# A change to a kernel

A Trainium2 kernel in raw Bass. Each change is traced through the code before it is run; then its result is given, and at the end why.

## The inputs

From the reference program:

~~~python
D_MODEL = 1024
BATCH = 1
SEQ = 256
DEPTH = 2
EPS = 1e-6
NEG_INF = -1e30
HEAD_DIM = 64
ATT_HEADS = 8
ATT_WIDTH = ATT_HEADS * HEAD_DIM
MOBA_BLOCK = 256
MOBA_TOPK = 3
MOBA_Q_CHUNK = 32
ROPE_THETA = 10000.0
CONV_WIDTH = 256
CONV_GROUPS = 4
CONV_KERNEL = 31
GLA_HEADS = 4
GLA_DK = 64
GLA_DV = 64
GLA_KWIDTH = GLA_HEADS * GLA_DK
GLA_VWIDTH = GLA_HEADS * GLA_DV
GLA_GATE_RANK = 16
GLA_TAU = 16.0
GLA_CHUNK = 64
MIX_WIDTH = ATT_WIDTH + CONV_WIDTH + GLA_VWIDTH
IN_WIDTH = 3 * ATT_WIDTH + 2 * CONV_WIDTH + 2 * GLA_KWIDTH + 2 * GLA_VWIDTH + GLA_GATE_RANK
D_FF = 2816
FFN_RES = 0.5
N_MOD = 9
DEPTH_2 = 4
N_MIXERS = 3
MEM_LEN = 256
DA_HEADS = 8
DA_QK_DIM = 64
DA_V_DIM = 2 * DA_QK_DIM
Q_BLOCK = 128
REL_BUCKETS = 32
REL_MAX_DIST = 128
HG_EXPAND = 128
HG_HEADS = D_MODEL // HG_EXPAND
HG_V_DIM = D_MODEL // HG_HEADS
HG_CHUNK = 64
SG_CHUNK = 128
SG_GROUPS = 8
SG_WIDTH = D_MODEL
SG_GROUP_DIM = SG_WIDTH // SG_GROUPS
CA_HEADS = 4
CA_HEAD_DIM = D_MODEL // CA_HEADS
def setup_inputs(seed=0):
    out = dict(first_inputs(seed))
    for name, value in second_inputs(seed + 1).items():
        if name != "x":
            out[name + "_2"] = value
    return out
def setup_inputs(seed=0):
    import zlib
    import numpy as np
    out = dict(_drawn_inputs(seed))
    spreads = {}
    factors = {'ffn1_norm': 2.807,
     'q_norm': 8.0,
     'k_norm': 8.0,
     'conv_b': 2.83,
     'conv_norm_g': 2.887,
     'conv_norm_b': 5.801,
     'gla_gate_b': 5.476,
     'gla_out_norm': 5.093,
     'ffn2_norm': 3.195,
     'norm_cross_2': 8.0,
     'norm_mem_2': 8.0,
     'norm_final_2': 2.819,
     'da_lk1_2': 3.573,
     'da_lk2_2': 6.297,
     'da_subln_2': 3.188,
     'hg_lower_bounds_2': 5.121,
     'hg_onorm_2': 6.033,
     'sg_vnorm_2': 8.0}
    for name, (base, spread) in spreads.items():
        noise = np.random.default_rng([zlib.crc32(name.encode()), seed]).standard_normal(out[name].shape)
        drawn = base * np.exp(spread * noise) if base else spread * noise
        out[name] = __import__('jax').numpy.asarray(drawn.astype(out[name].dtype))
    for name, factor in factors.items():
        out[name] = (out[name] * factor).astype(out[name].dtype)
    return out
~~~

## The kernel

This version passes the check below. Parts that the changes do not touch are left out, as marked.

~~~python
from contextlib import ExitStack
import numpy as np
import concourse.bass as bass
from concourse import mybir
F32 = mybir.dt.float32
F32R = mybir.dt.float32r
I32 = mybir.dt.int32
ALU = mybir.AluOpType
ACT = mybir.ActivationFunctionType
AX = mybir.AxisListType
P = 128
D = 1024
KT = D // P
S = 256
ST = S // P
DEPTH1 = 2
# ... lines 17 to 19 left out
HD = 64
EPS = 1e-6
NEG = -1e30
SLOTS = 4
UNIT = 2048
AHEAD = SLOTS - 1
N_MOD = 9
ADA_UNITS = N_MOD * D // 256
ADA_BUFS = 4
CONV_K = 31
TAU = 16.0
BUCKETS = 32
# ... lines 32 to 43 stand in the diff
        at, n = CONST[name]
        c[:a.shape[0], at:at + n] = a
# ... lines 46 to 49 left out
    rope = np.zeros((P, P))
# ... lines 51 to 81 left out
ROWS = {}
def _rows(tile, items):
    at = 0
    for name, n in items:
# ... lines 86 to 97 stand in the diff
                 pos=None, reads=None, modnorm=None, units=None, src=None, name=None, l=None, mixer=None,
                 uses=None, ada=None, last=None, gn=None, heads=None, masked=None, pairs=None, tree=None,
                 rope=None, j=None, layer=None, n=None, h=None, early=False, late=None, add=None, defer=None, turn=None, then=None):
        self.kind = kind
        self.i, self.gain, self.ready, self.bank = i, gain, ready, bank
        self.mod, self.source, self.free, self.pos = mod, source, free, pos
        self.reads, self.modnorm, self.units, self.src = reads, modnorm, units, src
        self.name, self.l, self.mixer, self.uses = name, l, mixer, uses
        self.ada, self.last, self.gn, self.heads = ada, last, gn, heads
        self.masked, self.pairs, self.tree, self.rope = masked, pairs, tree, rope
        self.j, self.layer, self.n, self.h, self.early, self.late = j, layer, n, h, early, late
        self.add, self.defer, self.turn, self.then = add, defer, turn, then
class Unit:
    def __init__(self, pos, slot, use, read, what, cols=256, token_major=False, bank=True):
        self.pos, self.slot, self.use, self.read, self.bank = pos, slot, use, read, bank
        self.what, self.cols, self.token_major = what, cols, token_major
class Plan:
    def __init__(self):
        self.stream = []
# ... lines 117 to 120 left out
    def unit(self, src, size, what, cols=256, token_major=False, bank=True):
# ... lines 122 to 135 left out
        st = Stage(kind="ffn", uses=list(self.uses), reads=list(self.reads), pos=len(self.stream))
        st.slots = [(s + i) % SLOTS for i in range(SLOTS)]
# ... lines 138 to 151 left out
def build(nc, a, out):
    ctx = ExitStack()
    with ctx:
        def sb(name, shape, dt=F32):
            return ctx.enter_context(nc.sbuf_tensor(name, shape, dt))
        def sem(name):
            return ctx.enter_context(nc.semaphore(name))
        raw = sb("raw", [P, SLOTS, UNIT])
# ... lines 160 to 167 left out
        glo = sb("glo", [P, 2, S], F32R)
        fhi = sb("fhi", [P, KT, S], F32R)
# ... lines 170 to 176 stand in the diff
        silu_c = sb("silu_c", [P, KT])
        taps = sb("taps", [P, DEPTH1, 2, CONV_K])
        rstd = sb("rstd", [P, 2, S])
        cs = sb("cs", [P, 2, S])
        gate_w = sb("gate_w", [P, DEPTH1, S])
        lower = sb("lower", [P, 2, KT])
        lam = sb("lam", [P, 16])
        stat = sb("stat", [P, 2, 16])
        W = sb("work", [P, 12860])
        ps = ctx.enter_context(nc.psum_tensor("ps", [P, 8, 512], F32))
        scratch = nc.dram_tensor("bias_rows", (P, 8, 384), F32, kind="Internal").ap()
        def const(name, rows=P):
            at, n = CONST[name]
            return con[0:rows, at:at + n]
        ident, ones, block = const("ident"), const("ones"), const("block")
        eps = const("eps")
        def col(name, i=0, n=1):
            tile, at = ROWS[name]
            return vec[:, VEC[tile] + at + i:VEC[tile] + at + i + n]
        def work(at, *dims):
            n = int(np.prod(dims))
            v = W[:, at:at + n]
            if len(dims) == 2:
                return v.rearrange("p (a b) -> p a b", a=dims[0])
            if len(dims) == 3:
                return v.rearrange("p (a b c) -> p a b c", a=dims[0], b=dims[1])
            return v
# ... lines 204 to 220 stand in the diff
        m_sq, m_rs = work(4608, 512), work(5120, 512)
        m_t, m_rope = work(5632, 2, 512), work(6656, 512)
# ... lines 223 to 241 left out
        hi_done = [sem(f"unit_hi{i}") for i in range(SLOTS)]
        lo_done = [sem(f"unit_lo{i}") for i in range(SLOTS)]
# ... lines 244 to 250 stand in the diff
            "ffn_hi ffn_lo ffn_scale x_new "
            "gn_sq gn_ss gn_ln gn_rs gn_out rope_mm rope_cos rope_done "
# ... lines 253 to 256 left out
        ada_landed = [sem(f"ada_landed{i}") for i in range(ADA_BUFS)]
        class Lane:
            def __init__(self, name, steps):
# ... lines 260 to 268 stand in the diff
        stages = plan.stages
        tally = dict.fromkeys("add defer norm modnorm ffn gn heads masked pairs tree rope project out diff".split(), 0)
# ... lines 271 to 274 left out
        def norm(name, i, ready, bank, mod=None, source=None):
            st = Stage(kind="norm", i=take("norm"), gain=(name, KT * i), ready=ready, bank=bank, mod=mod,
                       source=source, free=last_use[0], pos=len(plan.stream), reads=list(plan.reads),
                       modnorm=take("modnorm", mod is not None))
            stages.append(st)
            return st
        def project(name, units, src="h", l=0):
# ... lines 282 to 290 left out
        def ffn(w_in, w_out, mod=None, ada=None):
            st = plan.ffn(w_in, w_out)
            st.i, st.mod, st.ada = take("ffn"), mod, ada
            b = st.slots[1]
            last_use[0] = Unit(0, b, st.uses[b] + STEPS - 1, 0, None)
# ... lines 296 to 302 stand in the diff
            norm("ffn1_norm", l, ready, 2, mod=(l, 0))
            ready = ffn(a["ffn1_w_in"][l], a["ffn1_w_out"][l], mod=(l, 0), ada=((8, (4, 4) + 8 * (2,)), (52, 10 * (2,)))[l])
# ... lines 305 to 313 left out
            stages.append(Stage(kind="mix1", l=l, units=units, last=units[-1], gn=take("gn", 5), heads=take("heads", 8),
                                masked=take("masked", 8), pairs=take("pairs", 4), tree=take("tree"),
                                rope=take("rope", 4)))
# ... lines 317 to 319 left out
        for i in range(DEPTH2):
            wkv = a["ca_w_kv_2"][i]
            pos = len(plan.stream)
# ... lines 323 to 352 left out
            pos = len(plan.stream)
# ... lines 354 to 371 left out
        for st in stages:
# ... lines 373 to 376 left out
        for turn, st in enumerate(scaled_norms):
# ... lines 378 to 390 left out
        def split_ahead(split):
            at = [0]
            last = {}
            def ahead(pos, far=AHEAD):
                while at[0] < n_stream and at[0] <= pos + far:
                    s, use, _, size = plan.stream[at[0]]
                    if last.get(s, -1) >= max(pos, 0):
                        return
                    split(s, use, size)
                    last[s] = at[0]
                    at[0] += 1
            return ahead
        def tiles4(v, cols, keep=slice(None)):
            return v.rearrange("p (c t) -> p c t", t=cols)[:, keep, :]
        def ffn_pos(st, j):
            base = st.pos + 2 + 4 * (j - 1)
            return (st.pos, st.pos + 1, None, None) if j == 0 else (base, base + 1, base + 2, base + 3)
        def Lane_conv_s(l, k):
# ... lines 409 to 414 stand in the diff
            m = st.mixer
            if m.kind == "mix1":
# ... lines 417 to 428 left out
        def rows2(v):
            return v.rearrange("p (a b) -> p a b", a=2)
# ... lines 431 to 435 left out
        def _(sp):
            sent = [0]
            def load(semaphore, dst, src):
                sp.dma_start(dst, src).then_inc(semaphore, 16)
# ... lines 440 to 449 stand in the diff
                        sp.wait_ge(lo_done[s], use)
                    dst = raw[:, s, 0:size]
                    if size == D:
                        load(landed[s], dst, src)
                    else:
                        load(landed[s], dst.rearrange("p (k m) -> p k m", k=KT), src)
# ... lines 456 to 463 stand in the diff
                v = a[name]
                if len(v.shape) == 2:
                    v = v.rearrange("a b -> (a b)")
                return v.rearrange("(r c) -> r c", c=P)
# ... lines 468 to 485 stand in the diff
                    load(q["misc_in"], bias_rows[0:8, :], a["rel_bias_2"])
                    for n, name in enumerate(("da_lq1_2", "da_lk1_2", "da_lq2_2", "da_lk2_2")):
                        load(q["misc_in"], lam_in[:, n, :],
# ... lines 489 to 501 stand in the diff
                elif st.kind == "ffn":
                    stream(st.pos + 2)
                    if st.ada:
                        u, per = st.ada
                        stream(st.pos + 2 + 4)
                        if st.i:
                            sp.wait_ge(q["norm_lo"], 8 * (st.h + 1))
# ... lines 509 to 514 left out
                elif st.kind in ("project", "mix1", "out"):
                    if st.kind == "project" and st.name == "diff":
                        d = next(t for t in stages if t.kind == "diff" and t.units is st.units)
                        sp.wait_ge(q["ffn_lo"], STEPS * (3 + d.layer) + 1)
                        sp.wait_ge(q["bias_out"], 16)
# ... lines 520 to 527 left out
                elif st.kind == "final":
                    o = out.rearrange("o (t p) d -> p (o t) d", p=P)
                    for t in range(ST):
                        sp.wait_ge(q["final_c"], 4 * (t + 1))
                        load(q["out_done"], o[:, t:t + 1, :], tok[:, t:t + 1, :])
                    sp.wait_ge(q["out_done"], 16 * ST)
        @block_.gpsimd
        def _(pool):
            nc.gpsimd.memset(gate_w[96:128, :, :], 0.0).then_inc(q["pro_s"], 1)
            for s, use, _, size in plan.stream:
                if s in LO_ON_DVE:
                    continue
                pool.wait_ge(hi_done[s], use + 1)
                if use > 0:
                    pool.wait_ge(used[s], use)
                nc.gpsimd.tensor_tensor(wlo[:, s, 0:size], raw[:, s, 0:size], whi[:, s, 0:size].bitcast(F32),
                                        ALU.subtract).then_inc(lo_done[s], 1)
        @block_.scalar
        def _(act):
            f = nc.scalar.activation
            def round_hi(s, use, size):
                act.wait_ge(landed[s], 16 * (use + 1))
                if use > 0:
                    act.wait_ge(used[s], use)
# ... lines 552 to 577 stand in the diff
                i = st.i
                log_exp_tables()
                if 8 * i > 0:
                    act.wait_ge(q["norm_lo"], 8 * i)
                for p in range(4):
                    act.wait_ge(*st.ready[p])
                    if st.defer is not None:
# ... lines 585 to 593 stand in the diff
                f(rstd[:, 1, :], rstd[:, 0, :], ACT.Exp, scale=-0.5).then_inc(q["norm_rs"], 1)
                if st.source == "final" or st.defer is not None:
                    return
                if st.free and st.source is None:
                    act.wait_ge(used[st.free.slot], st.free.use + 1)
                hi = mhi if st.source == "mem" else hhi
                for k in range(KT):
                    act.wait_ge(q["norm_t"], 8 * st.turn + k + 1)
                    if st.mod is None:
                        f(hi[:, k, :], norm_x[:, k, :], ACT.Copy).then_inc(q["norm_hi"], 1)
                    else:
                        l, n = st.mod
                        at = 72 * l + 8 * (3 * n) + k
                        f(hi[:, k, :], norm_x[:, k, :], ACT.Identity, bias=mods[:, at:at + 1]).then_inc(q["norm_hi"], 1)
                if i:
                    ahead(st.pos)
            def ffn(st):
                A, B, _, O1 = st.slots
                for j in range(STEPS):
                    pa, pb, o0, o1 = ffn_pos(st, j)
                    ahead(pa)
                    if st.defer is not None:
                        act.wait_ge(read[A], st.reads[A] + j + 1)
                        f(silu_a, silu_a, ACT.Silu).then_inc(q["ffn_silu"], 1)
                    else:
# ... lines 619 to 621 left out
                        f(silu_a, ps[:, A, :], ACT.Silu).then_inc(read[A], 1)
# ... lines 623 to 626 left out
                    if st.defer is not None:
                        act.wait_ge(q["ffn_prod"], STEPS * st.defer + j + 1)
# ... lines 629 to 634 stand in the diff
                "c_k": (ACT.Copy, 1.0, lambda i: c_k), "c_q": (ACT.Copy, 0.125, lambda i: c_q),
# ... lines 636 to 835 left out
        def _(dve):
            v = nc.vector
            stt, tt, ts = v.scalar_tensor_tensor, v.tensor_tensor, v.tensor_scalar
            def take_lo(s, use, size):
                if s not in LO_ON_DVE:
                    return
                dve.wait_ge(hi_done[s], use + 1)
                if use > 0:
                    dve.wait_ge(used[s], use)
                tt(wlo[:, s, 0:size], raw[:, s, 0:size], whi[:, s, 0:size].bitcast(F32),
                   ALU.subtract).then_inc(lo_done[s], 1)
            ahead = split_ahead(take_lo)
# ... lines 848 to 858 stand in the diff
                v.memset(bias_cols[BUCKETS:BUCKETS + 1, :], NEG)
# ... lines 860 to 873 stand in the diff
                    pro(name + "_d", stt(dst, turns, -t1, angle, ALU.mult, ALU.add))
                    pro(name + "_e", stt(dst, turns, -t2, dst, ALU.mult, ALU.add))
                    pro(name + "_f", stt(dst, turns, -t3, dst, ALU.mult, ALU.add))
# ... lines 877 to 886 stand in the diff
                    m = ts(lam[:, j:j + 1], lam[:, j:j + 1], -LAM_INIT[j], None, ALU.add)
# ... lines 888 to 894 stand in the diff
                pro("mx_c", tt(lb[:, 0, :], lb[:, 0, :], bounds[:, 3, :], ALU.max))
                pro("mx_d", tt(lb[:, 4:8, :], bounds, lb[:, 0:1, :].broadcast_to([P, 4, KT]), ALU.subtract))
                dve.wait_ge(q["c_ready"], 5)
                pro("sum_a", tt(lb[:, 12, :], lb[:, 8, :], lb[:, 9, :], ALU.add))
                pro("sum_b", tt(lb[:, 12, :], lb[:, 12, :], lb[:, 10, :], ALU.add))
                pro("sum_c", tt(lb[:, 12, :], lb[:, 12, :], lb[:, 11, :], ALU.add))
                pro("inv", v.reciprocal(lb[:, 13, :], lb[:, 12, :]))
# ... lines 902 to 907 left out
            def ada_pair(u, s=0):
                for c in range(2):
                    dve.wait_ge(ada_landed[(u + c) % ADA_BUFS], 16 * ((u + c) // ADA_BUFS + 1))
                if reduced[s]:
                    dve.wait_ge(q["ada_red"], reduced[s])
                reduced[s] = u + 2
                for k in range(KT):
                    for c in range(2):
                        w, acc = ada_raw[:, (u + c) % ADA_BUFS, k, :], ada_acc[:, 2 * s + c, :]
# ... lines 917 to 923 stand in the diff
                dve.wait_ge(q["ada_red"], u1)
# ... lines 925 to 940 stand in the diff
                    if p > 1:
# ... lines 942 to 950 left out
            def norm(st):
                i = st.i
                if st.defer is not None:
                    low_of_x(st, 3)
                    add_up(st)
                    ahead(st.pos)
                    return
                add_up(st)
                if st.early:
                    ahead(st.pos)
                name, at = st.gain
                if st.mod is not None:
                    l, n = st.mod
                    sc = 72 * l + 8 * (3 * n + 1)
                    dve.wait_ge(q["norm_t"], 8 * st.turn)
                    stt(gain[:, :], mods[:, sc:sc + 8], 1.0, col(name, at, KT), ALU.add, ALU.mult)\
                        .then_inc(q["norm_gain"], 1)
                    dve.wait_ge(q["norm_gain"], st.modnorm + 1)
                dve.wait_ge(q["norm_rs"], i + 1)
                hi, lo = (mhi, mlo) if st.source == "mem" else (hhi, hlo)
                def low(k):
                    shift = 0.0
                    if st.mod is not None:
                        c = 72 * l + 24 * n + k
                        shift = mods[:, c:c + 1]
# ... lines 976 to 984 stand in the diff
                    return
                low(KT - 1)
                if i:
                    ahead(st.pos)
            def ffn(st):
                lo0 = STEPS * st.i
                A, B, _, O1 = st.slots
                for j in range(STEPS):
                    pa, pb, o0, o1 = ffn_pos(st, j)
                    ahead(pb if st.defer is None else pa)
                    if st.defer is not None:
# ... lines 996 to 1002 left out
                        tt(silu_a, rows2(ps[:, A, :]), root, ALU.mult).then_inc(read[A], 1)
# ... lines 1004 to 1006 left out
                        tt(product, rows2(ps[:, B, :]), root, ALU.mult).then_inc(read[B], 1)
# ... lines 1008 to 1013 left out
                        tt(glo[:, :, :], product, ghi[:, :, :].bitcast(F32), ALU.subtract).then_inc(q["ffn_lo"], 1)
# ... lines 1015 to 1019 left out
                    tt(product, silu_a, rows2(ps[:, B, :]), ALU.mult).then_inc(read[B], 1)
                    ahead(o1 if j else pb + 1, AHEAD if j < STEPS - 1 else 2)
                    dve.wait_ge(q["ffn_hi"], lo0 + j + 1)
                    tt(glo[:, :, :], product, ghi[:, :, :].bitcast(F32), ALU.subtract).then_inc(q["ffn_lo"], 1)
                    if st.ada and j < STEPS - 1:
# ... lines 1025 to 1030 stand in the diff
                    ada_columns(u0, u0 + sum(per), st.i + 2, O1)
                if st.mod:
# ... lines 1033 to 1036 left out
                    ts(scale_out[:, :], mods[:, c:c + 8], 0.5, None, ALU.mult).then_inc(q["ffn_scale"], 1)
# ... lines 1038 to 1052 left out
            def outp(st):
                for n, u in enumerate(st.units):
                    ahead(u.pos)
                    bank = out_bank(st, n)
# ... lines 1057 to 1132 left out
                m.then_inc(q["level_cp"], 1)
            def mix1(st):
# ... lines 1135 to 1140 stand in the diff
                            return
                        j, t = divmod(tap[0], 2)
# ... lines 1143 to 1151 left out
                def rope(b):
                    t = m_t[:, b % 2, :]
                    sin, cos = (cs[:, n:n + 1, :].broadcast_to([P, 2, S]) for n in (1, 0))
                    g = 2 * (st.rope + b)
                    dve.wait_ge(q["rope_mm"], st.rope + b + 1)
                    if st.rope + b > 0:
                        dve.wait_ge(q["rope_done"], st.rope + b)
                    tt(rows2(m_rope), rows2(ps[:, 6 + b % 2, :]), sin, ALU.mult).then_inc(q["rope_cos"], 1)
                    tt(rows2(t), rows2(t), cos, ALU.mult).then_inc(q["rope_cos"], 1)
# ... lines 1161 to 1193 left out
                causal = const("causal")
                gate_ready = 4 * l + 4
                def source(h, L):
# ... lines 1197 to 1292 left out
            def tree8(st):
                dve.wait_ge(q["mix_f"], MIX_F[0] + 16 + 4)
                def source(h, L):
# ... lines 1296 to 1371 left out
        def _(pe):
            mm = nc.tensor.matmul
            def turn(dst, src):
                n = src.shape[0]
                return nc.tensor.transpose(dst, src, ident[0:n, 0:n])
# ... lines 1377 to 1398 left out
            def unit(u, src, h, extra=()):
# ... lines 1400 to 1411 left out
                for m in range(u.cols // P if not u.token_major else ST):
                    for k in range(KT):
# ... lines 1414 to 1417 left out
                        if u.token_major:
# ... lines 1419 to 1421 left out
                            o = mm(dst, xl[:, k, c], th[:, k, :], start=False, stop=last)
                        else:
# ... lines 1424 to 1441 stand in the diff
                            k = 2 * p + kk
                            o = turn(ps[:, 4 + p, at:at + P], tok[:, t, P * k:P * k + P])
# ... lines 1444 to 1455 stand in the diff
                    turn(ps[:, 1, 32 * n:32 * n + CONV_K], conv_rows[0:CONV_K, n // 2, P * (n % 2):P * (n % 2) + P])
                turn(ps[0:BUCKETS, 1, 128:136], bias_rows[0:8, :]).then_inc(q["misc_turned"], 1)
                pe.wait_ge(*PRO.at(0, "cols"))
# ... lines 1459 to 1468 stand in the diff
                if st.bank < SLOTS:
                    if st.reads[st.bank] > 0:
                        pe.wait_ge(read[st.bank], st.reads[st.bank])
                if st.add is not None:
                    pe.wait_ge(q["norm_add"], 3 * st.add + 3)
                    for k in range(2):
                        o = mm(ps[:, st.bank, 0:S], ones, norm_x[:, k, :], start=k == 0, stop=k == 1)
                for p in range(4 if st.add is None else 0):
                    pe.wait_ge(q["norm_sq"], 4 * st.i + p + 1)
                    for k in (2 * p, 2 * p + 1):
                        o = mm(ps[:, st.bank, 0:S], ones, norm_x[:, k, :], start=k == 0, stop=k == KT - 1)
                o.then_inc(q["norm_ss"], 1)
# ... lines 1481 to 1549 left out
            def group_sum(g, bank, src, what):
                pe.wait_ge(q["gn_sq"], g + 1)
                mm(ps[:, bank, :], what, src, start=True, stop=True).then_inc(q["gn_ss"], 1)
            def level(st, L, Q, K, heads, dst, part):
# ... lines 1554 to 1566 left out
            def over_tokens(dst, V, cols, A):
                mm(dst[:, 0:S], V[:, 0, cols], A[:, 0:S], start=True, stop=False)
# ... lines 1569 to 1574 stand in the diff
                    if n == 2:
                        pe.wait_ge(*bank_read(us[1]))
# ... lines 1577 to 1589 left out
                pe.wait_ge(q["rope_done"], st.rope + 4)
# ... lines 1591 to 1634 left out
            def rope(st, b):
# ... lines 1636 to 1736 left out
            def outp(st):
                for n, u in enumerate(st.units):
# ... lines 1739 to 1742 left out
                    bank = out_bank(st, n)
# ... lines 1744 to 1778 left out
~~~

## The check

Each version is built for the chip and then run in the instruction-level simulator with its race detector on. The run must end, and the outputs must be finite and agree with the reference within bounds. A version can fail by a data race, a semaphore race, a deadlock, NaN or inf, wrong values, a read of memory that it has not written, or a refusal by the build. The simulator fills memory that was never written with NaN and refuses most reads of bytes that still belong to an earlier tile.

## Change 1, to the kernel above

~~~diff
--- before.py
+++ after.py
@@ -32,12 +32,13 @@
 LO_ON_DVE = (0, 1, 2, 3)
 CONST = {}
 _at = 0
-for _name, _n in (("ident", 128), ("ones", 128), ("block", 128), ("rope", 128), ("causal", 384),
-                  ("level", 7 * 128), ("tril", 128), ("freq", 1), ("eps", 1), ("one", 1), ("bucket", 384)):
+for _name, _n in (("ident", 128), ("ones", 128), ("freq", 1), ("eps", 1), ("one", 1), ("block", 128), ("rope", 128),
+                  ("causal", 384), ("level", 7 * 128), ("tril", 128), ("bucket", 384)):
     CONST[_name] = (_at, _n)
     _at += _n
 N_CONST = _at
 N_RESIDENT = CONST["bucket"][0]
+N_FIRST = CONST["block"][0]
 def shape_constants():
     c = np.zeros((P, N_CONST), np.float32)
     def put(name, a):
@@ -86,12 +87,11 @@
         ROWS[name] = (tile, at)
         at += n
     assert at <= P
-_rows(0, (("ffn1_norm", 16), ("mix_norm", 16), ("ffn2_norm", 16), ("c", 8), ("norm_mem_2", 8),
-          ("norm_final_2", 8), ("hg_lower_bounds_2", 32), ("sg_vnorm_2", 8), ("conv_b", 4),
+_rows(0, (("c", 8), ("ffn1_norm", 16), ("ada_b0", 72)))
+_rows(1, (("mix_norm", 16), ("ffn2_norm", 16), ("norm_mem_2", 8), ("norm_final_2", 8), ("hg_lower_bounds_2", 32), ("sg_vnorm_2", 8), ("conv_b", 4),
           ("conv_norm_g", 4), ("conv_norm_b", 4), ("gla_gate_b", 4)))
-_rows(1, (("norm_mix_2", 32), ("norm_cross_2", 32), ("norm_ffn_2", 32), ("da_subln_2", 2),
+_rows(2, (("norm_mix_2", 32), ("norm_cross_2", 32), ("norm_ffn_2", 32), ("da_subln_2", 2),
           ("hg_onorm_2", 1), ("q_norm", 2), ("k_norm", 2), ("gla_out_norm", 2)))
-_rows(2, (("ada_b0", 72),))
 _rows(3, (("ada_b1", 72),))
 class Stage:
     def __init__(self, kind, i=None, gain=None, ready=None, bank=None, mod=None, source=None, free=None,
@@ -170,7 +170,8 @@
         flo = sb("flo", [P, KT, S], F32R)
         con = sb("con", [P, N_RESIDENT])
         vec = sb("vec", [P, 380])
-        VEC = (0, 128, 236, 308)
+        VEC_COLS = (96, 104, 105, 72)
+        VEC = (0, 96, 200, 305)
         mods = sb("mods", [P, 2 * N_MOD * KT])
         gain = sb("gain", [P, KT])
         scale_out = sb("scale_out", [P, KT])
@@ -204,17 +205,17 @@
         norm_x = work(0, KT, S)
         silu_a, product = work(2048, 2, S), work(2560, 2, S)
         tok = work(2048, ST, D)
+        tok_mem, tok_x = (raw[:, n, :].rearrange("p (t d) -> p t d", t=ST) for n in range(2))
+        mem = raw[:, 2, :].rearrange("p (k s) -> p k s", k=KT)
         ada_acc, ada_raw = work(3584, 4, 256), work(4608, ADA_BUFS, KT, 256)
         rows = raw[:, 3, 0:512].rearrange("p (t c) -> p t c", t=4)
         conv_rows = raw[:, 3, 512:1024].rearrange("p (l c) -> p l c", l=DEPTH1)
         bucket = raw[:, 3, 1024:1408]
-        pos_i = raw[:, 3, 1408:1664].bitcast(I32)
-        bias_rows, bias_cols = raw[:, 3, 1664:1696], raw[:, 3, 1696:1704]
-        bias_vec = raw[:, 3, 1664:2048]
-        angle, turns, turned_sin, turned_cos = (raw[:, 2, 256 * n:256 * (n + 1)] for n in range(4))
-        bias_line = raw[:, 2, 1024:1408]
-        lb = raw[:, 2, 1408:1536].rearrange("p (n c) -> p n c", n=16)
-        lam_in = raw[:, 2, 1536:2048].rearrange("p (n c) -> p n c", n=4)
+        bias_line = raw[:, 3, 1408:1792]
+        bias_rows, bias_cols = raw[:, 3, 1792:1824], raw[:, 3, 1824:1832]
+        lam_in, lb = work(3072, 4, P), work(3072, 16, KT)
+        angle, turns = work(3072, S), work(3328, S)
+        pos_i, turned_sin, turned_cos = cs[:, 0, :].bitcast(I32), cs[:, 1, :], cs[:, 0, :]
         mq, mk, mv = work(0, 4, S), work(1024, 4, S), work(2048, ST, 512)
         m_s, m_pt = work(3072, 2, 384), work(3840, 2, 384)
         conv_h, conv_acc = work(11776, 2, S + CONV_K - 1), work(12348, 2, S)
@@ -244,7 +245,7 @@
         used = [sem(f"unit_used{i}") for i in range(SLOTS)]
         read = [sem(f"bank_read{i}") for i in range(SLOTS)]
         q = {n: sem(n) for n in (
-            "const_in mem_in token_in rows_in misc_in bias_out aux_in "
+            "const_in const_rest mem_in token_in rows_first rows_in misc_in bias_out aux_in "
             "rows_turned misc_turned bias_mm vec_copied tok_turned tok_copied pro_v pro_s c_ready "
             "ada_sum ada_red ada_col "
             "ffn_out ffn_silu ffn_prod norm_sq norm_add norm_ss norm_ln norm_rs norm_gain norm_t norm_hi norm_lo "
@@ -260,9 +261,10 @@
                 self.sem, self.steps = q[name], steps.split()
             def at(self, i, name):
                 return self.sem, i * len(self.steps) + self.steps.index(name) + 1
-        PRO = Lane("pro_v", "vec cols line pos ang sin_a sin_b sin_c sin_d sin_e sin_f sin cos_a cos_b cos_c "
-                   "cos_d cos_e cos_f cos_g cos lam_m lam_s lam_d lam cols_s mx_a mx_b mx_c mx_d sum_a sum_b sum_c "
+        PRO = Lane("pro_v", "vec vec_rest cols line cols_s lam_m lam_s pos ang sin_a sin_b sin_c sin_d sin_e sin_f sin cos_a cos_b "
+                   "cos_c cos_d cos_e cos_f cos_g cos lam_d lam mx_a mx_b mx_c mx_d sum_a sum_b sum_c "
                    "inv e0 e1 lb_a lb lb_rest")
+        FIRST_ROWS = ("c", "ffn1_norm", "ada_b0")
         LEVELS = 9
         LAM_INIT = [0.8 - 0.6 * float(np.exp(-0.3 * 3 * j)) for j in range(2)]
         plan = Plan()
@@ -296,7 +298,7 @@
             stages.append(st)
             return [(q["x_new"], 4 * st.i + p + 1) for p in range(4)]
         stages.append(Stage(kind="prologue"))
-        norm("norm_mem_2", 0, [(q["tok_copied"], p + 1) for p in range(4)], 4, source="mem")
+        norm("norm_mem_2", 0, [(q["tok_copied"], p + 1) for p in range(4)], 2, source="mem")
         stages.append(Stage(kind="start"))
         ready = [(q["tok_copied"], p + 5) for p in range(4)]
         for l in range(DEPTH1):
@@ -409,6 +411,9 @@
             return q["conv_s"], 4 * l + k
         def tree_base(n):
             return n
+        ADA_BY_PE = (4, 8)
+        def summed(u):
+            return 8 * (u if isinstance(u, int) and u <= ADA_BY_PE[0] else u - ADA_BY_PE[1] + ADA_BY_PE[0])
         SG_V = SG_T = 4
         MIX_F = (0, 20)
         def mixer_tile(st, k):
@@ -440,10 +445,9 @@
             def stream(upto):
                 while sent[0] < min(upto, n_stream):
                     s, use, src, size = plan.stream[sent[0]]
-                    if use == 0 and s >= 2:
-                        sp.wait_ge(*PRO.at(0, "lb_rest"))
-                        sp.wait_ge(q["bias_out"], 16)
-                        sp.wait_ge(q["c_ready"], 5)
+                    if use == 0:
+                        sp.wait_ge(*((q["tok_turned"], 4), (q["tok_turned"], 8), (q["norm_t"], 8),
+                                     (q["bias_out"], 16))[s])
                     if use > 0:
                         sp.wait_ge(hi_done[s], use)
                     if use > 0:
@@ -456,8 +460,10 @@
                     sent[0] += 1
             def ada(u):
                 l, w = divmod(u, ADA_UNITS)
-                if u >= ADA_BUFS:
-                    sp.wait_ge(q["ada_sum"], 8 * (2 * ((u - ADA_BUFS) // 2) + 2))
+                if ADA_BUFS + ADA_BY_PE[0] <= u < ADA_BUFS + ADA_BY_PE[1]:
+                    sp.wait_ge(q["ada_red"], u - ADA_BUFS + 1)
+                elif u >= ADA_BUFS:
+                    sp.wait_ge(q["ada_sum"], summed(2 * ((u - ADA_BUFS) // 2) + 2))
                 view = a["ada_w"][l].rearrange("(k p) m -> p k m", p=P)
                 load(ada_landed[u % ADA_BUFS], ada_raw[:, u % ADA_BUFS], view[:, :, 256 * w:256 * (w + 1)])
             def flat(name):
@@ -468,18 +474,26 @@
             for st in stages:
                 if st.kind == "prologue":
                     c = a["constants"]
-                    load(q["const_in"], con[:, :], c[:, 0:N_RESIDENT])
-                    load(q["mem_in"], tok, a["mem_2"].rearrange("o (t p) d -> p (o t) d", p=P))
-                    for name, (tile, at) in ROWS.items():
+                    load(q["const_in"], con[:, 0:N_FIRST], c[:, 0:N_FIRST])
+                    def row(semaphore, name):
+                        tile, at = ROWS[name]
                         if name in ("q_norm", "k_norm", "gla_out_norm"):
                             for half in (0, HD):
-                                load(q["rows_in"], rows[at:at + DEPTH1, tile, half:half + HD], a[name])
+                                load(semaphore, rows[at:at + DEPTH1, tile, half:half + HD], a[name])
                         elif name.startswith("ada_b"):
-                            load(q["rows_in"], rows[at:at + 72, tile, :],
+                            load(semaphore, rows[at:at + 72, tile, :],
                                  a["ada_b"][int(name[-1])].rearrange("(r c) -> r c", c=P))
                         else:
                             src = flat(name)
-                            load(q["rows_in"], rows[at:at + src.shape[0], tile, :], src)
+                            load(semaphore, rows[at:at + src.shape[0], tile, :], src)
+                    for name in FIRST_ROWS:
+                        row(q["rows_first"], name)
+                    load(q["mem_in"], tok_mem, a["mem_2"].rearrange("o (t p) d -> p (o t) d", p=P))
+                    for u in range(2):
+                        ada(u)
+                    for name in ROWS:
+                        if name not in FIRST_ROWS:
+                            row(q["rows_in"], name)
                     load(q["misc_in"], conv_rows[0:CONV_K], a["conv_w"].rearrange("l k c -> k l c"))
                     load(q["misc_in"], bucket[0:BUCKETS + 1, :], c[0:BUCKETS + 1, N_RESIDENT:N_CONST])
                     load(q["misc_in"], pos_i, a["positions"].partition_broadcast(P).rearrange("p a s -> p (a s)"))
@@ -489,13 +503,16 @@
                              a[name].partition_broadcast(P).rearrange("p a b -> p (a b)"))
                     sp.wait_ge(q["pro_s"], 1)
                     load(q["misc_in"], gate_w[112:128, :, :], a["gla_gate_w"].rearrange("l r c -> r l c"))
-                    for u in range(ADA_BUFS):
+                    for u in range(2, ADA_BUFS):
                         ada(u)
-                    sp.wait_ge(q["tok_turned"], 4)
-                    load(q["token_in"], tok, a["x"].rearrange("o (t p) d -> p (o t) d", p=P))
-                    for u in range(ADA_BUFS, 8):
+                    load(q["token_in"], tok_x, a["x"].rearrange("o (t p) d -> p (o t) d", p=P))
+                    for u in range(4, 6):
+                        ada(u)
+                    stream(1)
+                    for u in range(6, 8):
                         ada(u)
                     stream(2)
+                    load(q["const_rest"], con[:, N_FIRST:], c[:, N_FIRST:N_RESIDENT])
                     sp.wait_ge(*PRO.at(0, "line"))
                     load(q["bias_out"], scratch.rearrange("r h c -> h r c"),
                          bias_line[0:8, :].rearrange("h (o c) -> h o c", o=1).broadcast_to([8, P, 384]))
@@ -552,26 +569,20 @@
                 f(whi[:, s, 0:size], raw[:, s, 0:size], ACT.Copy).then_inc(hi_done[s], 1)
             ahead = split_ahead(round_hi)
             def prologue(st):
+                act.wait_ge(*PRO.at(0, "vec"))
+                f(silu_c[:, :], col("c", 0, KT), ACT.Silu).then_inc(q["c_ready"], 1)
                 for p in range(4):
                     act.wait_ge(q["tok_turned"], p + 1)
-                    f(x[:, 2 * p:2 * p + 2, :], ps[:, 4 + p, :], ACT.Copy).then_inc(q["tok_copied"], 1)
-                act.wait_ge(*PRO.at(0, "vec"))
-                f(silu_c[:, :], col("c", 0, KT), ACT.Silu).then_inc(q["c_ready"], 1)
+                    f(mem[:, 2 * p:2 * p + 2, :], ps[:, 4 + p, :], ACT.Copy).then_inc(q["tok_copied"], 1)
+            def rope_tables():
                 act.wait_ge(*PRO.at(0, "sin"))
                 f(cs[:, 1, :], turned_sin, ACT.Sin).then_inc(q["c_ready"], 1)
                 act.wait_ge(*PRO.at(0, "cos"))
                 f(cs[:, 0, :], turned_cos, ACT.Sin).then_inc(q["c_ready"], 1)
-                act.wait_ge(*PRO.at(0, "lam_s"))
-                f(lam[:, 8:12], lam[:, 4:8], ACT.Exp).then_inc(q["c_ready"], 1)
-                act.wait_ge(*PRO.at(0, "mx_d"))
-                f(lb[:, 8:12, :], lb[:, 4:8, :], ACT.Exp).then_inc(q["c_ready"], 1)
             def start(st):
                 for p in range(4):
                     act.wait_ge(q["tok_turned"], 4 + p + 1)
-                    act.wait_ge(q["norm_t"], 8)
-                    act.wait_ge(q["norm_sq"], 4)
                     f(x[:, 2 * p:2 * p + 2, :], ps[:, 4 + p, :], ACT.Copy).then_inc(q["tok_copied"], 1)
-                ahead(-1)
             def log_exp_tables():
                 nc.scalar.preload_act_table_set("natural_log_exp_and_others")
             def norm(st):
@@ -585,9 +596,12 @@
                         name, at = st.gain
                         for k in (2 * p, 2 * p + 1):
                             f(fhi[:, k, :], x[:, k, :], ACT.Copy, scale=col(name, at + k)).then_inc(q["norm_hi"], 1)
-                    f(norm_x[:, 2 * p:2 * p + 2, :], x[:, 2 * p:2 * p + 2, :], ACT.Square).then_inc(q["norm_sq"], 1)
+                    src = mem if st.source == "mem" else x
+                    f(norm_x[:, 2 * p:2 * p + 2, :], src[:, 2 * p:2 * p + 2, :], ACT.Square).then_inc(q["norm_sq"], 1)
                 if st.early or st.defer is not None:
                     ahead(st.pos)
+                if i == 1:
+                    ahead(-1, 1)
                 act.wait_ge(q["norm_ss"], i + 1)
                 f(rstd[:, 0, :], ps[:, st.bank, 0:S], ACT.Ln, bias=eps, scale=1.0 / D).then_inc(q["norm_ln"], 1)
                 act.wait_ge(q["norm_ln"], i + 1)
@@ -629,6 +643,13 @@
                     if st.uses[O1] + j > 0:
                         act.wait_ge(used[O1], st.uses[O1] + j)
                     f(ghi[:, :, :], product, ACT.Copy).then_inc(q["ffn_hi"], 1)
+                    if (st.i, j) == (0, 8):
+                        rope_tables()
+                    if (st.i, j) == (3, 1):
+                        f(lam[:, 8:12], lam[:, 4:8], ACT.Exp).then_inc(q["c_ready"], 1)
+                    if (st.i, j) == (3, 3):
+                        act.wait_ge(*PRO.at(0, "mx_d"))
+                        f(lb[:, 8:12, :], lb[:, 4:8, :], ACT.Exp).then_inc(q["c_ready"], 1)
                 ahead(ffn_pos(st, STEPS)[3] - 2, 2)
             COPIES = {
                 "c_r": (ACT.Silu, 1.0, lambda i: c_r), "c_g": (ACT.Copy, 1.0, lambda i: c_g),
@@ -848,11 +869,16 @@
             def pro(name, ins):
                 ins.then_inc(q["pro_v"], 1)
                 dve.wait_ge(*PRO.at(0, name))
-            def prologue(st):
+            def first_columns(st):
                 dve.wait_ge(q["rows_turned"], 1)
-                for t, n in enumerate((128, 105, 72, 72)):
-                    m = v.tensor_copy(vec[:, VEC[t]:VEC[t] + n], ps[:, 0, 128 * t:128 * t + n])
-                pro("vec", m)
+                pro("vec", v.tensor_copy(vec[:, 0:VEC_COLS[0]], ps[:, 0, 0:VEC_COLS[0]]))
+                dve.wait_ge(q["c_ready"], 1)
+                ada_pair(0, 0)
+            def other_columns(st):
+                dve.wait_ge(q["rows_turned"], 2)
+                for t in range(1, 4):
+                    m = v.tensor_copy(vec[:, VEC[t]:VEC[t] + VEC_COLS[t]], ps[:, 0, 128 * t:128 * t + VEC_COLS[t]])
+                pro("vec_rest", m)
                 dve.wait_ge(q["misc_turned"], 1)
                 for n in range(4):
                     v.tensor_copy(taps[:, n // 2, n % 2, :], ps[:, 1, 32 * n:32 * n + CONV_K])
@@ -860,14 +886,24 @@
                 pro("cols", v.tensor_copy(bias_cols[0:BUCKETS, :], ps[0:BUCKETS, 1, 128:136]))
                 dve.wait_ge(q["misc_turned"], 2)
                 pro("line", v.tensor_copy(bias_line[0:8, :], ps[0:8, 0, 0:384]))
-                pro("pos", v.tensor_copy(angle, pos_i))
-                pro("ang", ts(angle, angle, const("freq"), None, ALU.mult))
+                pro("cols_s", ts(lam[:, 14:16], col("q_norm", 0, 2), 0.125, None, ALU.mult))
+                tt(lam_in[:, 0, :], lam_in[:, 0, :], lam_in[:, 1, :], ALU.mult)
+                pro("lam_m", tt(lam_in[:, 2, :], lam_in[:, 2, :], lam_in[:, 3, :], ALU.mult))
+                v.tensor_reduce(lam[:, 4:6], rows2(lam_in[:, 0, :]), AX.X, ALU.add)
+                pro("lam_s", v.tensor_reduce(lam[:, 6:8], rows2(lam_in[:, 2, :]), AX.X, ALU.add))
+            def prologue(st):
+                first_columns(st)
+                other_columns(st)
+                ada_pair(2, 1)
+            def turned_angle(name, dst, shift):
                 turn = 2 * np.pi
                 t1 = 6.28125
                 t2 = float(np.float32(np.round((turn - t1) * 2 ** 22) / 2 ** 22))
                 t3 = float(turn - t1 - t2)
                 magic = 1.5 * 2 ** 23
-                for name, dst, shift in (("sin", turned_sin, 0.0), ("cos", turned_cos, 0.25)):
+                if not shift:
+                    pro("pos", v.tensor_copy(angle, pos_i))
+                    pro("ang", ts(angle, angle, const("freq"), None, ALU.mult))
                     pro(name + "_a", ts(turns, angle, 1.0 / turn, shift, ALU.mult, ALU.add))
                     pro(name + "_b", ts(turns, turns, magic, None, ALU.add))
                     pro(name + "_c", ts(turns, turns, magic, None, ALU.subtract))
@@ -877,10 +913,7 @@
                     if shift:
                         pro(name + "_g", ts(dst, dst, turn / 4, None, ALU.add))
                     pro(name, ts(dst, dst, 3.1415925, -3.1415925, ALU.min, ALU.max))
-                tt(lam_in[:, 0, :], lam_in[:, 0, :], lam_in[:, 1, :], ALU.mult)
-                pro("lam_m", tt(lam_in[:, 2, :], lam_in[:, 2, :], lam_in[:, 3, :], ALU.mult))
-                v.tensor_reduce(lam[:, 4:6], rows2(lam_in[:, 0, :]), AX.X, ALU.add)
-                pro("lam_s", v.tensor_reduce(lam[:, 6:8], rows2(lam_in[:, 2, :]), AX.X, ALU.add))
+            def lambdas():
                 dve.wait_ge(q["c_ready"], 4)
                 pro("lam_d", tt(lam[:, 0:2], lam[:, 10:12], lam[:, 8:10], ALU.subtract))
                 for j in range(2):
@@ -888,7 +921,7 @@
                 pro("lam", m)
                 for j in range(2):
                     ts(lam[:, 12 + j:13 + j], col("da_subln_2", j), 1.0 - LAM_INIT[j], None, ALU.mult)
-                pro("cols_s", ts(lam[:, 14:16], col("q_norm", 0, 2), 0.125, None, ALU.mult))
+            def lower_bounds():
                 bounds = col("hg_lower_bounds_2", 0, 32).rearrange("p (n k) -> p n k", n=4)
                 pro("mx_a", tt(lb[:, 0, :], bounds[:, 0, :], bounds[:, 1, :], ALU.max))
                 pro("mx_b", tt(lb[:, 0, :], lb[:, 0, :], bounds[:, 2, :], ALU.max))
@@ -917,7 +950,7 @@
                         if k == 0:
                             m = ts(acc, w, silu_c[:, 0:1], None, ALU.mult)
                         else:
-                            dve.wait_ge(q["ada_sum"], 8 * u + 2 * k + c - 1)
+                            dve.wait_ge(q["ada_sum"], summed(u) + 2 * k + c - 1)
                             m = stt(acc, w, silu_c[:, k:k + 1], acc, ALU.mult, ALU.add)
                         m.then_inc(q["ada_sum"], 1)
             def ada_columns(u0, u1, batch, bank):
@@ -925,16 +958,12 @@
                 for l in range(DEPTH1):
                     a0, a1 = max(2 * u0, 72 * l), min(2 * u1, 72 * (l + 1))
                     if a0 < a1:
-                        m = tt(mods[:, a0:a1], ps[:, bank, a0:a1], vec[:, VEC[2 + l] + a0 - 72 * l:VEC[2 + l] + a1 - 72 * l], ALU.add)
+                        m = tt(mods[:, a0:a1], ps[:, bank, a0:a1], col(f"ada_b{l}", a0 - 72 * l, a1 - a0), ALU.add)
                 m.then_inc(q["ada_col"], 1)
                 dve.wait_ge(q["ada_col"], batch)
             def start(st):
-                dve.wait_ge(q["c_ready"], 1)
-                dve.wait_ge(q["tok_turned"], 8)
-                for u in range(0, 8, 2):
-                    ada_pair(u, u // 2 % 2)
+                ahead(-1, 1)
                 ada_columns(0, 8, 1, 3)
-                ahead(-1)
             def add_up(st):
                 for p in range(1, 4 if st.add is not None else 1):
                     dve.wait_ge(q["norm_sq"], 4 * st.i + p + 1)
@@ -976,9 +1005,10 @@
                     dve.wait_ge(q["norm_hi"], 8 * i + k + 1)
                     stt(lo[:, k, :], norm_x[:, k, :], shift, hi[:, k, :].bitcast(F32), ALU.add, ALU.subtract)\
                         .then_inc(q["norm_lo"], 1)
+                src = mem if st.source == "mem" else x
                 for k in range(KT):
                     g = gain[:, k:k + 1] if st.mod is not None else col(name, at + k)
-                    stt(norm_x[:, k, :], x[:, k, :], g, rstd[:, 1, :], ALU.mult, ALU.mult).then_inc(q["norm_t"], 1)
+                    stt(norm_x[:, k, :], src[:, k, :], g, rstd[:, 1, :], ALU.mult, ALU.mult).then_inc(q["norm_t"], 1)
                     if k and st.source != "final":
                         low(k - 1)
                 if st.source == "final":
@@ -1025,6 +1055,14 @@
                         u0, per = st.ada
                         for n in range(per[j] // 2):
                             ada_pair(u0 + sum(per[:j]) + 2 * n, n)
+                    if (st.i, j) == (0, 4):
+                        turned_angle("sin", turned_sin, 0.0)
+                    if (st.i, j) == (0, 6):
+                        turned_angle("cos", turned_cos, 0.25)
+                    if (st.i, j) == (3, 2):
+                        lambdas()
+                    if (st.i, j) == (3, 4):
+                        lower_bounds()
                 ahead(ffn_pos(st, STEPS)[3] - 2, 1)
                 if st.ada:
                     u0, per = st.ada
@@ -1135,6 +1173,8 @@
                 us, l = st.units, st.l
                 tap = [0]
                 base = 2 * CONV_K * l
+                dve.wait_ge(q["const_rest"], 16)
+                dve.wait_ge(q["c_ready"], 3)
                 def taps_on(n):
                     for _ in range(n):
                         if tap[0] >= 2 * CONV_K:
@@ -1424,18 +1464,25 @@
                             o = product(dst, (th[:, k, c], tl[:, k, c]), xh[:, k, :], xl[:, k, :], k == 0, k == KT - 1)
                 o.then_inc(used[u.slot], 1)
             def ada_pair(u, s, bank):
-                pe.wait_ge(q["ada_sum"], 8 * (u + 2))
+                pe.wait_ge(q["ada_sum"], summed(u + 2))
                 for c in range(2):
                     for t in range(2):
                         at = 2 * (u + c) + t
                         dst = ps[:, bank, at:at + 1] if isinstance(u, int) else ps[:, bank, bass.ds(at, 1)]
                         o = mm(dst, ada_acc[:, 2 * s + c, P * t:P * t + P], ones[:, 0:1], start=True, stop=True)
                 o.then_inc(q["ada_red"], 2)
-            def turn_tokens(n):
+            def ada_direct(u, bank):
+                pe.wait_ge(ada_landed[u % ADA_BUFS], 16 * (u // ADA_BUFS + 1))
+                for t in range(2):
+                    dst = ps[:, bank, 2 * u + t:2 * u + t + 1]
+                    for k in range(KT):
+                        o = mm(dst, ada_raw[:, u % ADA_BUFS, k, P * t:P * t + P], silu_c[:, k:k + 1], start=k == 0,
+                               stop=k == KT - 1)
+                o.then_inc(q["ada_red"], 1)
+            def turn_tokens(n, tok):
                 for p in range(4):
                     if n:
                         pe.wait_ge(q["tok_copied"], p + 1)
-                        pe.wait_ge(q["norm_ln"], 1)
                     for kk in range(2):
                         for t in range(ST):
                             at = 256 * kk + P * t
@@ -1444,12 +1491,14 @@
                     o.then_inc(q["tok_turned"], 1)
             def prologue(st):
                 pe.wait_ge(q["const_in"], 16)
+                pe.wait_ge(q["rows_first"], 16 * len(FIRST_ROWS))
+                turn(ps[:, 0, 0:VEC_COLS[0]], rows[0:VEC_COLS[0], 0, :]).then_inc(q["rows_turned"], 1)
                 pe.wait_ge(q["mem_in"], 16)
-                turn_tokens(0)
-                n_rows = sum(2 if r in ("q_norm", "k_norm", "gla_out_norm") else 1 for r in ROWS)
+                turn_tokens(0, tok_mem)
+                n_rows = sum(2 if r in ("q_norm", "k_norm", "gla_out_norm") else 1 for r in ROWS) - len(FIRST_ROWS)
                 pe.wait_ge(q["rows_in"], 16 * n_rows)
-                for t, n in enumerate((128, 105, 72, 72)):
-                    o = turn(ps[:, 0, 128 * t:128 * t + n], rows[0:n, t, :])
+                for t in range(1, 4):
+                    o = turn(ps[:, 0, 128 * t:128 * t + VEC_COLS[t]], rows[0:VEC_COLS[t], t, :])
                 o.then_inc(q["rows_turned"], 1)
                 pe.wait_ge(q["misc_in"], 16 * 9)
                 for n in range(4):
@@ -1459,10 +1508,12 @@
                 mm(ps[0:8, 0, 0:384], bias_cols[0:BUCKETS + 1, :], bucket[0:BUCKETS + 1, :], start=True,
                    stop=True).then_inc(q["misc_turned"], 1)
             def start(st):
+                ada_pair(0, 0, 3)
                 pe.wait_ge(q["token_in"], 16)
-                turn_tokens(1)
-                for u in range(0, 8, 2):
-                    ada_pair(u, u // 2 % 2, 3)
+                turn_tokens(1, tok_x)
+                ada_pair(2, 1, 3)
+                for u in range(*ADA_BY_PE):
+                    ada_direct(u, 3)
             def norm(st, late=False):
                 if (st.early or st.defer is not None) and not late:
                     return
@@ -1569,6 +1620,7 @@
                 return mm(dst[:, P:S], V[:, 1, cols], A[:, S:S + P], start=False, stop=True)
             def mix1(st):
                 us, l = st.units, st.l
+                pe.wait_ge(q["const_rest"], 16)
                 for n, u in enumerate(us):
                     extra = [(q["gn_out"], st.gn + n - 9)] if n >= 10 else []
                     unit(u, "h", st.h, extra)
~~~

### Trace

1. Hunks in order.
- CONST is reordered and N_FIRST splits the resident load.
- `_rows` is redistributed over four tiles; VEC and VEC_COLS follow.
- `tok_mem`, `tok_x` and `mem` go to raw slots 0, 1 and 2. `lam_in`, `lb`, `angle` and `turns` go to work 3072..3584. `pos_i`, `turned_sin` and `turned_cos` go to `cs`.
- Semaphores `const_rest` and `rows_first` are new, and PRO is reordered.
- The memory norm moves to bank 2.
- `ADA_BY_PE` and `summed` are new; SP `stream`, `ada` and the prologue loads change.
- ACT: prologue, `rope_tables`, start, norm source, hooks at ffn (0,8), (3,1), (3,3).
- DVE: `first_columns`, `other_columns`, `turned_angle`, `lambdas`, `lower_bounds`, hooks at (0,4), (0,6), (3,2), (3,4).
- mix1 waits, PE `ada_direct`, `turn_tokens`, prologue, start, and a `const_rest` wait in PE mix1.

2. Constants. The first load covers ident, ones, freq, eps and one, 259 columns. The prologue and the first norms read ident, ones, eps and, at ffn 0, freq. The printed later users, in mix1, wait on `const_rest` at 16 on DVE and on PE. No gap shows in the printed lines.

3. Rows. Tile 0 holds 8+16+72 = 96. Tile 1 holds 16+16+8+8+32+8+4+4+4+4 = 104. Tile 2 holds 32·3+2+1+2+2+2 = 105. Tile 3 holds 72. Starts 0, 96, 200, 305 end at 377, under 380. `ada_columns` now goes through `col(f"ada_b{l}", ...)`, which finds the right tile. Three loads feed `rows_first`, matching 16·3. The counts close.

4. Raw slots. Does the first weight load overwrite tokens? Slot 0 waits `tok_turned` 4 (memory turned). Slot 1 waits `tok_turned` 8 (x turned). Slot 2 waits `norm_t` 8, the last stt reading `mem`; the squares come earlier through `norm_ss`, `norm_ln` and `norm_rs`. Slot 3 waits `bias_out` 16, issued after "line", by which time rows and conv_rows were turned. All four close on those waits.

5. Ada counts. `summed(4)` = 32 and `summed(8)` = 32, since units 4..7 no longer increment `ada_sum`. DVE pair 0 takes it to 16, pair 2 to 32. SP: u = 4, 5 wait 16; u = 6, 7 wait 32; u = 8 waits `ada_red` 5, reached when PE finishes unit 4 directly (2+2+1). `ada_columns(0, 8, 1, 3)` waits `ada_red` 8 = 4+4. Before SP reaches `ada(6)` it has sent every misc load that DVE needs ahead of `ada_pair(2, 1)`, so there is no cycle. The fp32 operands of `ada_direct` both lie in SBUF and its output in PSUM, all legal.

6. Bank 0 in the prologue. PE turns tile 0 into `ps[:, 0, 0:96]` and increments `rows_turned` to 1; DVE then copies those columns. PE meanwhile passes `mem_in`, turns memory into banks 4..7, waits `rows_in`, and turns tiles 1..3 into bank 0 columns 128 on. Does PE wait for the "vec" copy? No printed line makes it, and neither `mem_in` nor `rows_in` depends on DVE. The Trainium skill's PSUM page says a TensorE write and a VectorE read in one bank and quadrant at the same time collide even at disjoint columns. The bytes differ, and sixteen transposes plus the arrival of many row loads lie between, so a real overlap is unlikely. It remains an unordered bank pair, possible rather than certain as a report.

7. Position and rope buffers. lam_in's last read is "lam_s" in the prologue, awaited through `pro`, before `angle` overwrites work 3072. `pos_i` lies in cs[:, 0], read at "pos"; turned_cos writes there afterwards. Overwriting itself is ordered by DVE waits.

8. Body of `turned_angle`. The old loop header stood at 16 spaces with its body at 20. The new text replaces it with `if not shift:` at the same 16 spaces, then `pro("pos", ...)` and `pro("ang", ...)` at 20. The unchanged lines `pro(name + "_a", ts(turns, angle, 1.0 / turn, shift, ...))` through `pro(name, ts(dst, dst, 3.1415925, ...))` remain at 20. In the kernel, `pro(name + "_d", ...)` stands at 20 spaces, which confirms it. So the whole body belongs to `if not shift:`.

9. Run by hand. `turned_angle("sin", turned_sin, 0.0)` at ffn (0,4): shift 0.0, so pos, ang, sin_a..sin_f and sin are issued. PRO positions: vec 1, vec_rest 2, cols 3, line 4, cols_s 5, lam_m 6, lam_s 7, pos 8, ang 9, sin_a..sin_f 10..15, sin 16. `pro_v` reaches 16. `turned_angle("cos", turned_cos, 0.25)` at (0,6): 0.25 is true, `not shift` is false, and nothing is issued. `pro_v` stays 16. The positions of cos_a..cos_g are 17..23 and cos is 24.

10. Who waits for 24? ACT at (0,8) calls `rope_tables()`: `PRO.at(0, "sin")`, 16, passes; then `act.wait_ge(*PRO.at(0, "cos"))`, 24. The next `pro` on DVE is lam_d in `lambdas()` at ffn (3,2). DVE first needs ffn (0,9) and `dve.wait_ge(q["ffn_hi"], lo0 + j + 1)` = 10, which only ACT's step 9 supplies, behind the blocked wait. If STEPS ended at 9, DVE would still stop, at the latest at mix1's `c_ready` 3, which needs the cosine activation. ACT and DVE wait on each other for ever.

11. Later hooks. ACT at (3,1) reads lam[:, 4:8] without an own wait on "lam_s", but the intervening ffn waits on later DVE increments order it. ACT at (3,3) waits "mx_d"; DVE issues `lower_bounds()` at the end of its step (3,4), after waiting `ffn_hi` for step 4. ACT gives that only after leaving (3,3). Is that a second cycle? The printed path says yes: ACT's step 4 stands behind the mx_d wait. If ffn 3 runs the deferred path, its middle lines are left out, so that case is not settled; the first stop does not depend on it.

12. Weighing. The missing cosine steps are decided by indentation on every schedule: `pro_v` stops at 16 while ACT demands 24 in the first feed-forward. The (3,3) cycle lies beyond it. The bank 0 pair of step 6 comes earlier in time but needs an overlap or a bank-wide order check to be reported. The forecast is a hang.

Verdict before the run: it deadlocks (chance of passing: 3 in 100).

### Result

The version failed with a data race.

~~~text
PsumBankConflict: PSUM bank conflict (core 0): PE WRITE(ps) and the earlier DVE READ(ps) both use PSUM bank 0, partitions 0-31, and nothing orders them: the earlier instruction is DVE instruction #1 and engine PE is only synchronized with DVE instructions through #0.
Prior Instruction I-5282 : DVE TensorCopy wait:S[rows_turned]>=1 out=[dt.float32@vec_set:[[380, 128], [1, 96]]] in=[dt.float32@ps_set:[[4096, 128], [1, 96]]]  update:S[pro_v]++1
Current Instruction I-11089 :  PE Matmult wait:S[rows_in]>=352 out=[dt.float32@ps_set+128:[[4096, 128], [1, 104]]] in=[dt.float32@con_set:[[1923, 104], [1, 104]], dt.float32@raw_set+6272:[[8192, 104], [1, 128]]] start_tensor_calc=True stop_tensor_calc=True is_transpose=True tile_size=(128, 128) tile_position=(0, 0) 
~~~

## Trying a fix

Step 6: `I-11089`, the PE transpose waiting for `rows_in` 352, writes bank 0 without ordering after `I-5282`, the DVE "vec" copy. PE must wait for "vec". Steps 8 to 10 and 11 name two later stops, also mended: skipped cosine steps, and ACT's "mx_d" wait one step early.

~~~diff
--- before.py
+++ after.py
@@ -648,5 +648,5 @@
                     if (st.i, j) == (3, 1):
                         f(lam[:, 8:12], lam[:, 4:8], ACT.Exp).then_inc(q["c_ready"], 1)
-                    if (st.i, j) == (3, 3):
+                    if (st.i, j) == (3, 4):
                         act.wait_ge(*PRO.at(0, "mx_d"))
                         f(lb[:, 8:12, :], lb[:, 4:8, :], ACT.Exp).then_inc(q["c_ready"], 1)
@@ -902,7 +902,8 @@
                 t3 = float(turn - t1 - t2)
                 magic = 1.5 * 2 ** 23
-                if not shift:
-                    pro("pos", v.tensor_copy(angle, pos_i))
-                    pro("ang", ts(angle, angle, const("freq"), None, ALU.mult))
+                for name, dst, shift in ((name, dst, shift),):
+                    if not shift:
+                        pro("pos", v.tensor_copy(angle, pos_i))
+                        pro("ang", ts(angle, angle, const("freq"), None, ALU.mult))
                     pro(name + "_a", ts(turns, angle, 1.0 / turn, shift, ALU.mult, ALU.add))
                     pro(name + "_b", ts(turns, turns, magic, None, ALU.add))
@@ -1498,4 +1499,5 @@
                 n_rows = sum(2 if r in ("q_norm", "k_norm", "gla_out_norm") else 1 for r in ROWS) - len(FIRST_ROWS)
                 pe.wait_ge(q["rows_in"], 16 * n_rows)
+                pe.wait_ge(*PRO.at(0, "vec"))
                 for t in range(1, 4):
                     o = turn(ps[:, 0, 128 * t:128 * t + VEC_COLS[t]], rows[0:VEC_COLS[t], t, :])
~~~

The "vec" copy needs only `rows_turned` 1, so PE's new wait adds no cycle, and "vec_rest" follows it. `pro_v` now reaches 24 before `rope_tables` asks for it. At step (3, 4) ACT gives `ffn_hi` first, so DVE can reach "mx_d" while ACT waits. The remaining risk is a lifetime clash in work 3072 or a left-out reader of the late constants. Chance of passing: 77 in 100.

The patched version passed the check.

The pass confirms the "vec" wait as the cure for the reported pair; the patched version was not run on a chip. The wait holds PE's later row transposes until a copy that needs only `rows_turned` 1, so it gives up just that overlap. The cosine and (3, 4) hunks match printed faults, but no run tested either alone. By the printed lines, calling `lower_bounds()` at DVE step (3, 3) would also end the second stop in place of the moved ACT wait; that was not run.

## Why change 1 failed

The deciding rule is the message's: a PE write and a DVE read of one bank and quadrant need an ordering edge, though their bytes are disjoint. The added wait supplies it, since the copy itself increments `pro_v` on completion.

The starting kernel turned all four tiles before its single increment, and PE's next bank 0 write stood behind `PRO.at(0, "cols")`.

The Trainium skill's PSUM page says such accesses collide on the chip even at disjoint columns, with wrong reads and error 1004. So a chip is exposed whenever the two overlap in time.

The trace in hindsight. Step 6 found the exact pair and the missing wait. It then assumed that "a real overlap is unlikely" makes it "possible rather than certain as a report". A race detector asks for an ordering edge, not for an overlap, and step 6 had shown that none exists. Step 12 rightly named "a bank-wide order check" as enough for a report, but did not count on the detector making that check. It ranked the hang above a pair that is met in the prologue, before the first feed-forward.

The hang of steps 8 to 10 stands by the printed lines, but the failing run stopped before it could show. The patched version issues the cosine steps, because the `pro` lines now stand in a loop that always runs once, with only "pos" and "ang" under `if not shift:`.

Step 11's cycle at (3,3) was not reached either. It holds for the path whose lines are printed. In the patched version ACT waits for "mx_d" at (3,4), after giving the `ffn_hi` that DVE needs to reach `lower_bounds()`. The pass shows that neither stop remains.

To carry over. When a change puts a PE write after another engine's access to the same PSUM bank and quadrant, as by splitting one fill into two with a VectorE read between them, look for an order from that access to the write, by bank and quadrant rather than by columns. It may be a direct wait or a chain of waits through other engines. If neither exists, count it as a certain report of the race detector however far apart the two seem in time.
